# A change to a kernel

A Trainium2 kernel in Tile for eight cores. Each change is traced through the code before it is run; then its result is given, and at the end why.

## The inputs

From the reference program:

~~~python
D_MODEL = 2048
BATCH = 1
SEQ = 512
DEPTH = 2
N_EVEN = (DEPTH + 1) // 2
N_ODD = DEPTH // 2
W_A = D_MODEL // 2
W_B = D_MODEL // 2
HEAD_DIM = 64
CONV_A = 3
CONV_B = 31
W_C = D_MODEL
POOL_WINDOWS = (2, 4, 8, 16)
N_POOL_GROUPS = len(POOL_WINDOWS)
G_C = W_C // N_POOL_GROUPS
EVEN_IN = 4 * W_A + 3 * W_B
ODD_IN = 2 * W_C
EPS = 1e-6
kernel_name = "hybrid_shortconv_conformer_pool_sandwich"
_drawn_inputs = setup_float32
def setup_float32(seed: int = 0) -> dict:
    key = jax.random.key(0)
    ks = jax.random.split(key, 24)
    f32 = jnp.float32
    def nrm(k, shape, scale):
        return jax.random.normal(k, shape, f32) * scale
    def gain(k, shape):
        return 1.0 + 0.05 * jax.random.normal(k, shape, f32)
    return {
        "x": jax.random.normal(ks[0], (BATCH, SEQ, D_MODEL), f32),
        "e_norm_pre": gain(ks[1], (N_EVEN, D_MODEL)),
        "e_norm_post": gain(ks[2], (N_EVEN, D_MODEL)),
        "e_w_in": nrm(ks[3], (N_EVEN, D_MODEL, EVEN_IN), D_MODEL ** -0.5),
        "e_a_conv": nrm(ks[4], (N_EVEN, CONV_A, W_A), CONV_A ** -0.5),
        "e_b_conv": nrm(ks[5], (N_EVEN, CONV_B, W_B), CONV_B ** -0.5),
        "e_b_conv_bias": nrm(ks[6], (N_EVEN, W_B), 0.02),
        "e_b_ln_g": gain(ks[7], (N_EVEN, W_B)),
        "e_b_ln_b": nrm(ks[8], (N_EVEN, W_B), 0.02),
        "e_w_out": nrm(ks[9], (N_EVEN, W_A + W_B, D_MODEL), (W_A + W_B) ** -0.5),
        "o_norm_pre": gain(ks[10], (N_ODD, D_MODEL)),
        "o_norm_post": gain(ks[11], (N_ODD, D_MODEL)),
        "o_w_in": nrm(ks[12], (N_ODD, D_MODEL, ODD_IN), D_MODEL ** -0.5),
        "o_c_w": nrm(ks[13], (N_ODD, N_POOL_GROUPS, G_C, G_C), G_C ** -0.5),
        "o_c_b": nrm(ks[14], (N_ODD, N_POOL_GROUPS, G_C), 0.02),
        "o_c_scale": gain(ks[15], (N_ODD, W_C)),
        "o_w_out": nrm(ks[16], (N_ODD, W_C, D_MODEL), W_C ** -0.5),
    }
def setup_float32(seed=0):
    import zlib
    import numpy as np
    out = dict(_drawn_inputs(seed))
    spreads = {}
    factors = {'e_b_conv_bias': 3.101, 'e_b_ln_b': 6.75}
    for name, (base, spread) in spreads.items():
        noise = np.random.default_rng([zlib.crc32(name.encode()), seed]).standard_normal(out[name].shape)
        drawn = base * np.exp(spread * noise) if base else spread * noise
        out[name] = __import__('jax').numpy.asarray(drawn.astype(out[name].dtype))
    for name, factor in factors.items():
        out[name] = (out[name] * factor).astype(out[name].dtype)
    return out
def setup_inputs():
    return {k: jnp.asarray(v).astype(jnp.bfloat16) for k, v in setup_float32(0).items()}
~~~

## The kernel

This version passes the check below.

~~~python
import contextlib
import ml_dtypes
import numpy as np
from concourse import mybir
import concourse.bass as bass
from concourse.libnrt import PhysicalAddress
from concourse.replica_groups import get_dma_mask_from_physical, logical_to_physical_core_id
AF = mybir.ActivationFunctionType
ALU = mybir.AluOpType
AX = mybir.AxisListType
ALL = ("core_a", "core_b", "hbm")
EPS = 1e-6
D = 2048
WB = 1024
def input_shard_spec():
    return {
        "x": (None, ALL, None),
        "e_norm_post": (None, ALL),
        "e_a_conv": (None, None, ALL),
        "e_b_conv": (None, None, ALL),
        "e_b_conv_bias": (None, ALL),
        "e_b_ln_g": (None, ALL),
        "e_b_ln_b": (None, ALL),
        "e_w_out": (None, None, ALL),
        "o_norm_pre": (None, ALL),
        "o_norm_post": (None, ALL),
        "o_c_w": (None, ("core_a", "core_b"), None, "hbm"),
        "o_c_b": (None, ("core_a", "core_b"), "hbm"),
        "o_c_scale": (None, ALL),
        "o_w_out": (None, None, ALL),
    }
def pool_bands():
    i, o = np.arange(128)[:, None], np.arange(128)[None, :]
    out = np.zeros((4, 128, 3, 128), np.float32)
    for g in range(4):
        w = 2 << g
        inside = ((i <= o) & (o - i < w)).astype(np.float32)
        out[g, :, 0] = inside / w - (i == o)
        out[g, :, 1] = (o - (i - 128) < w).astype(np.float32) / w
        out[g, :, 2] = inside / np.minimum(o + 1, w) - (i == o)
    return out.astype(ml_dtypes.bfloat16)
def tap_masks():
    k = np.arange(32)[:, None]
    shift, step = k % 4 == np.arange(4)[None, :], k // 4 == np.arange(8)[None, :]
    return np.concatenate([shift, step], 1).astype(ml_dtypes.bfloat16)
def kernel(tc, ins, outs):
    nc = tc.nc
    bf = mybir.dt.bfloat16
    f32 = mybir.dt.float32
    i32 = mybir.dt.int32
    x, out = ins["x"], outs[0]
    PSUM = bass.MemoryType.PSUM
    ET = mybir.EngineType
    SYNC = mybir.DependencyInfo(mybir.DependencyClass.Sync, mybir.DependencyReason.DATA)
    def after(inst, other):
        tc.add_manual_dep(inst.ins, other.ins.name, SYNC, reason="pace")
    with (
        tc.tile_pool(name="sb", bufs=1) as P,
        tc.tile_pool(name="wk", bufs=2) as W,
        tc.tile_pool(name="pacc", bufs=4, space=PSUM) as PA,
        tc.tile_pool(name="ptr", bufs=2, space=PSUM) as PT,
        tc.tile_pool(name="pms", bufs=2, space=PSUM) as PM,
    ):
        xt = P.tile([128, 4, 256], bf, name="xt")
        hT = [P.tile([128, 8, 4, 64], bf, name=f"hT{i}") for i in range(4)]
        w0 = [P.tile([128, 16, 128], bf, name=f"w0_{b}") for b in range(7)]
        wo0 = P.tile([128, 16, 256], bf, name="wo0")
        w1 = [P.tile([128, 16, 256], bf, name=f"w1_{b}") for b in range(2)]
        cw = P.tile([128, 4, 256], bf, name="cw")
        wo1 = P.tile([128, 16, 256], bf, name="wo1")
        xo = P.tile([128, 4, 256], bf, name="xo")
        gp0 = P.tile([128, 256], bf, name="gp0")
        gp1 = P.tile([128, 256], bf, name="gp1")
        g0r = P.tile([16, 128], bf, name="g0r")
        prm = P.tile([8, 128], bf, name="prm")
        prl = P.tile([8, 128], bf, name="prl")
        wr = P.tile([32, 128], bf, name="wr")
        tapm = P.tile([32, 12], bf, name="tapm")
        uA = [P.tile([128, 8, 256], bf, name=f"uA{h}") for h in range(2)]
        uB = [P.tile([128, 8, 256], bf, name=f"uB{h}") for h in range(2)]
        h1 = [P.tile([128, 8, 2, 128], bf, name=f"h1_{q}") for q in range(4)]
        pp = [P.tile([128, 2, 128], bf, name=f"pp{q}") for q in range(4)]
        band = P.tile([128, 3, 128], bf, name="band")
        u1 = [hT[q].rearrange("p r k t -> p (r k t)") for q in range(4)]
        u1 = [t.rearrange("p (r c t) -> p r c t", r=8, c=2) for t in u1]
        orx = [P.tile([128, 8, 256], bf, name=f"orx{q}") for q in range(4)]
        lnr = [P.tile([128, 8, 4], f32, name=f"lnr{h}") for h in range(2)]
        ysr = [P.tile([128, 8, 4], f32, name=f"ysr{q}") for q in range(4)]
        zsr = [P.tile([128, 8, 1], f32, name=f"zsr{q}") for q in range(4)]
        warm = P.tile([128, 1], f32, name="warm")
        nc.vector.memset(warm[:], 0.0)
        nc.vector.memset(wr[:], 0.0)
        nc.vector.memset(prm[:], 0.0)
        nc.vector.memset(prl[:], 0.0)
        dma = nc.sync.dma_start
        xr = x[0].rearrange("t (k j c) -> j t k c", j=2, k=4)
        dma(out=xt[0:64], in_=xr[0])
        nc.scalar.dma_start(out=xt[64:128], in_=xr[1])
        pid = nc.partition_id()
        nc.scalar.activation(warm[:], warm[:], AF.Silu)
        nc.scalar.dma_start(out=g0r[:], in_=ins["e_norm_pre"][0].rearrange("(k p) -> k p", p=128))
        nc.scalar.dma_start(out=wr[0:31], in_=ins["e_b_conv"][0])
        wv = ins["e_w_in"][0].rearrange("(k p) (b n) -> p k b n", p=128, b=7)
        AX_, AB_, AC_, AZ_, BV_, BG_, BZ_ = range(7)
        def load_w0(b, k0, k1):
            return dma(out=w0[b][:, k0:k1], in_=wv[:, k0:k1, b, bass.ds(pid * 128, 128)])
        load_w0(BG_, 0, 8)
        load_w0(BG_, 8, 16)
        load_w0(BV_, 0, 4)
        gated = [load_w0(BV_, k, k + 4) for k in (4, 8, 12)]
        paced = gated[1:]
        for b in (AX_, AC_, BZ_, AZ_, AB_):
            n = 4 if b in (AX_, AC_, AB_) else 8
            for k in range(0, 16, n):
                paced.append(load_w0(b, k, k + n))
        ln_gate = paced[13]
        wo0v = ins["e_w_out"][0].rearrange("(k p) n -> p k n", p=128)
        w1v = ins["o_w_in"][0].rearrange("(k p) (b n) -> p k b n", p=128, b=2)
        wo1v = ins["o_w_out"][0].rearrange("(k p) n -> p k n", p=128)
        for k0 in (8, 12, 0, 4):
            paced.append(dma(out=wo0[:, k0 : k0 + 4], in_=wo0v[:, k0 : k0 + 4]))
        for b in range(2):
            for k0 in (0, 4, 8, 12):
                paced.append(
                    dma(out=w1[b][:, k0 : k0 + 4], in_=w1v[:, k0 : k0 + 4, b, bass.ds(pid * 256, 256)])
                )
        cwv = ins["o_c_w"][0, 0].rearrange("(j k p) n -> p j k n", p=128, j=2)
        for j in range(2):
            paced.append(dma(out=cw[:, 2 * j : 2 * j + 2], in_=cwv[:, bass.ds((pid + j) % 2, 1)]))
        bands = nc.inline_tensor(pool_bands(), name="pool_bands")
        paced.append(dma(out=band[:], in_=bands[bass.ds(pid // 2, 1)]))
        for k0 in (0, 4, 8, 12):
            paced.append(dma(out=wo1[:, k0 : k0 + 4], in_=wo1v[:, k0 : k0 + 4]))
        for i in range(4, len(paced)):
            after(paced[i], paced[i - (4 if i < 18 else 3)])
        last_loads = paced[-4:]
        st_gate = paced[27]
        ident = P.tile([128, 128], bf, name="ident")
        ones = P.tile([128, 256], bf, name="ones")
        mhalf = P.tile([128, 2], f32, name="mhalf")
        nc.vector.memset(ones[:], 1.0)
        nc.vector.memset(mhalf[:], -0.5)
        def consts():
            nc.gpsimd.affine_select(
                out=ident[:], in_=ones[:, 0:128], pattern=[[-1, 128]], compare_op=ALU.is_equal,
                fill=0.0, base=0, channel_multiplier=1,
            )
        def pw(dst, src):
            nc.gpsimd.tensor_tensor(out=dst, in0=src, in1=mhalf[0 : src.shape[0], 0 : src.shape[1]], op=ALU.pow)
        g0c = P.tile([128, 16], f32, name="g0c")
        xg = P.tile([128, 4, 4, 64], bf, name="xg")
        hx = [P.tile([128, 4, 64], bf, name=f"hx{i}") for i in range(4)]
        pair = P.tile([128, 64], f32, name="pair")
        def xnorm():
            pp = PM.tile([128, 512], f32, name="pm")
            pg = PM.tile([128, 512], f32, name="pm")
            nc.tensor.matmul(pg[:, 0:16], lhsT=g0r[:], rhs=ident[0:16, 0:16], start=True, stop=True)
            nc.vector.tensor_tensor(out=pair[:], in0=ident[:, 0:64], in1=ident[:, 64:128], op=ALU.add)
            ss = P.tile([128, 2], f32, name="ss")
            junk = [P.tile([128, 2, 256], bf, name=f"junk{i}") for i in range(2)]
            nc.scalar.activation(junk[0][:], xt[:, 0:2], AF.Square, scale=D ** -0.5, accum_out=ss[:, 0:1])
            nc.vector.tensor_tensor_reduce(
                out=junk[1][:], in0=xt[:, 2:4], in1=xt[:, 2:4], op0=ALU.mult, op1=ALU.add,
                scale=1.0 / D, scalar=0.0, accum_out=ss[:, 1:2],
            )
            nc.vector.tensor_copy(g0c[:], pg[:, 0:16])
            ps = [PT.tile([128, 8, 64], f32, name="pT").rearrange("p a b -> p (a b)") for _ in range(2)]
            def tp(i):
                for kk in range(2):
                    nc.tensor.matmul(
                        ps[i // 2][:, (2 * (i % 2) + kk) * 128 :][:, 0:128], lhsT=xt[:, i, kk * 128 : kk * 128 + 128],
                        rhs=ident[:], start=True, stop=True,
                    )
            tp(0)
            nc.tensor.matmul(pp[0:64, 16:18], lhsT=pair[:], rhs=ss[:], start=True, stop=True)
            tp(1)
            tp(2)
            tp(3)
            wp = PA.tile([128, 512], f32, name="acc")
            warmup(wp, 3)
            ms = P.tile([64, 1], f32, name="ms")
            nc.vector.tensor_scalar(
                out=ms[:], in0=pp[0:64, 16:17], scalar1=pp[0:64, 17:18], scalar2=EPS, op0=ALU.add, op1=ALU.add
            )
            r = P.tile([64, 1], f32, name="r0")
            pw(r[:], ms[:])
            dr = P.tile([64, 64], bf, name="dr")
            def gain(i):
                nc.vector.tensor_tensor(
                    out=xg[:, i].rearrange("p (j k) t -> p k j t", j=2),
                    in0=ps[i // 2][:, (i % 2) * 256 : (i % 2) * 256 + 256].rearrange("p (k j t) -> p k j t", k=2, j=2),
                    in1=g0c[:, 4 * i : 4 * i + 4].rearrange("p (j k) -> p k j", j=2).unsqueeze(3).to_broadcast([128, 2, 2, 64]),
                    op=ALU.mult,
                )
            def scale(i):
                last = nc.vector.tensor_tensor(
                    out=hx[i][:], in0=xg[:, i], in1=pp[:, 64:128].unsqueeze(1).to_broadcast([128, 4, 64]), op=ALU.mult
                )
                bcast(
                    hT[i].rearrange("p r k t -> p r (k t)"), hx[i].rearrange("p k t -> p (k t)"),
                    "R p f -> S p R f", hT[i][:],
                )
                if i:
                    after(gated[i - 1], last)
            gain(0)
            nc.vector.tensor_scalar(out=dr[:], in0=ident[0:64, 0:64], scalar1=r[:, 0:1], scalar2=None, op0=ALU.mult)
            nc.tensor.matmul(pp[:, 64:128], lhsT=ones[0:64, 0:128], rhs=dr[:], start=True, stop=True)
            gain(1)
            scale(0)
            scale(1)
            warmup(wp, 14)
            gain(2)
            scale(2)
            gain(3)
            scale(3)
        psends = {}
        osends = {}
        def bits(arm, r, target):
            me = arm.logical - arm.logical % 8
            return get_dma_mask_from_physical(
                logical_to_physical_core_id(me + r), logical_to_physical_core_id(me + target)
            )
        def xswap():
            s = sem()
            for arm in tc.SwitchCoreId([ET.Pool], n=128):
                r = arm.logical % 8
                dst = xo[64 * (r % 2) : 64 * (r % 2) + 64, r // 2]
                due = 0
                for c in [(r + i) % 8 for i in range(1, 9)]:
                    src = xt[64 * (c % 2) : 64 * (c % 2) + 64, c // 2]
                    if c == r:
                        nc.gpsimd.tensor_copy(dst, src)
                        continue
                    mask = bits(arm, r, c)
                    pa = PhysicalAddress.from_phys(logical_to_physical_core_id(arm.logical - r + c))
                    cc.remote_dma(
                        dst, src, remote_sem=s, pid=pa.pnc, routing_id=pa.rid, dma_engine_mask=mask, local_sem=psent
                    )
                    psends[arm.logical] = psends.get(arm.logical, 0) + mask.bit_count()
                    due += bits(arm, c, r).bit_count()
                arrived.append(cc.wait_inc(s, due, acquire=[xo[:]]))
        def warmup(wp, n):
            for i in range(n):
                nc.tensor.matmul(wp[:, 0:256], lhsT=ident[:], rhs=ones[:], start=True, stop=True)
        rows, todo = {}, []
        def param_loads():
            nrow = 0
            load = nc.gpsimd.dma_start
            load(out=tapm[:], in_=nc.inline_tensor(tap_masks(), name="tap_masks")[:, :])
            for name, ap in (
                ("bbias", ins["e_b_conv_bias"][:, :]),
                ("aconv", ins["e_a_conv"][0]),
                ("lng", ins["e_b_ln_g"][:, :]),
                ("lnb", ins["e_b_ln_b"][:, :]),
                ("g1", ins["o_norm_pre"][0].rearrange("(k p) -> k p", p=128)),
                ("cb", ins["o_c_b"][0, 0].rearrange("(k p) -> k p", p=128)),
                ("cs", ins["o_c_scale"][0].rearrange("(k p) -> k p", p=128)),
            ):
                n = ap.shape[0]
                rows[name] = nrow
                dst = prm if nrow < 5 else prl
                todo.append((dst[nrow % 5 if nrow < 5 else nrow - 5 :][0:n, :], ap))
                nrow += n
            for dst, ap in todo[:3]:
                load(out=dst, in_=ap)
        def mid_param_loads():
            for dst, ap in todo[3:]:
                nc.gpsimd.dma_start(out=dst, in_=ap)
        def late_param_loads():
            nc.gpsimd.dma_start(out=gp0[:], in_=ins["e_norm_post"][0].partition_broadcast(128))
            nc.gpsimd.dma_start(out=gp1[:], in_=ins["o_norm_post"][0].partition_broadcast(128))
        pc = P.tile([128, 8], f32, name="pc")
        pcl = P.tile([128, 8], f32, name="pcl")
        wcol = P.tile([128, 32], bf, name="wcol")
        sel = P.tile([128, 32], bf, name="sel")
        wst = P.tile([128, 32, 32], bf, name="wst")
        wm = P.tile([32, 4, 4, 32], bf, name="wm")
        def tap_rows():
            for c in range(4):
                nc.vector.tensor_tensor(
                    out=wm[:, c], in0=wr[:, 32 * c : 32 * c + 32].unsqueeze(1).to_broadcast([32, 4, 32]),
                    in1=tapm[:, 0:4].unsqueeze(2).to_broadcast([32, 4, 32]), op=ALU.mult,
                )
            for s in range(4):
                nc.vector.tensor_scalar(
                    out=sel[32 * s : 32 * s + 32], in0=ident[32 * s : 32 * s + 32, 32 * s : 32 * s + 32],
                    scalar1=0.5, scalar2=None, op0=ALU.mult,
                )
        def params():
            pp = PM.tile([128, 512], f32, name="pm")
            for c in range(4):
                nc.tensor.matmul(
                    pp[:, 8 * c : 8 * c + 8], lhsT=wm[:, c].rearrange("k s m -> k (s m)"), rhs=tapm[:, 4:12],
                    start=True, stop=True,
                )
            nc.tensor.matmul(pp[:, 32:40], lhsT=prm[:], rhs=ident[0:8, 0:8], start=True, stop=True)
            nc.vector.tensor_copy(wcol[:], pp[:, 0:32])
            nc.vector.tensor_copy(pc[:], pp[:, 32:40])
            nc.vector.tensor_tensor(
                out=wst[:], in0=sel[:].unsqueeze(1).to_broadcast([128, 32, 32]),
                in1=wcol[:].unsqueeze(2).to_broadcast([128, 32, 32]), op=ALU.mult,
            )
        def late_params():
            pp = PM.tile([128, 512], f32, name="pm")
            nc.tensor.matmul(pp[:, 0:8], lhsT=prl[:], rhs=ident[0:8, 0:8], start=True, stop=True)
            nc.vector.tensor_copy(pcl[:], pp[:, 0:8])
        def col(name, i=0):
            c = rows[name] + i
            return pc[:, c : c + 1] if c < 5 else pcl[:, c - 5 : c - 4]
        yst = [P.tile([128, 4], f32, name=f"yst{q}") for q in range(4)]
        def xstat():
            for q in range(4):
                jk = W.tile([128, 256], bf, name="jk")
                nc.scalar.activation(jk[:], xo[:, q], AF.Square, scale=D ** -0.5, accum_out=yst[q][:, 3:4])
        glu = P.tile([128, 30 + 512], bf, name="glu")
        acx = P.tile([128, 2 + 512], bf, name="acx")
        nc.vector.memset(glu[:, 0:30], 0.0)
        nc.vector.memset(acx[:, 0:2], 0.0)
        im = [P.tile([128, 4, 284], bf, name=f"im{h}") for h in range(2)]
        for t in im:
            nc.vector.memset(t[96:128, :, 280:284], 0.0)
        def im2col(h):
            for c in range(4):
                eng = nc.gpsimd if c == 3 else nc.vector
                for s in range(4):
                    n = 284 if s < 3 else 283
                    eng.tensor_copy(
                        im[h][32 * s : 32 * s + 32, c, 0:n],
                        glu[32 * c : 32 * c + 32, 256 * h + s : 256 * h + s + n],
                    )
        ths = {}
        def gat(h, pg):
            ths[h] = P.tile([128, 256], bf, name=f"th{h}")
            nc.scalar.activation(ths[h][:], pg[:, 0:256], AF.Tanh, scale=0.5)
        def val(h, pv):
            nc.vector.scalar_tensor_tensor(
                out=glu[:, 30 + 256 * h : 286 + 256 * h], in0=ths[h][:], scalar=1.0, in1=pv[:, 0:256],
                op0=ALU.add, op1=ALU.mult,
            )
        cbt = [P.tile([128, 256], bf, name=f"cb{h}") for h in range(2)]
        def convB(h):
            ps = PA.tile([128, 512], f32, name="acc")
            for j in range(8):
                for c in range(4):
                    nc.tensor.matmul(
                        ps[32 * c : 32 * c + 32, 0:256], lhsT=wst[:, 8 * c + j], rhs=im[h][:, c, 4 * j : 4 * j + 256],
                        start=(j == 0), stop=(j == 7), tile_position=(0, 32 * c),
                    )
            sq = P.tile([128, 256], bf, name="sq", bufs=2)
            nc.scalar.activation(cbt[h][:], ps[:, 0:256], AF.Identity, bias=col("bbias"))
            nc.scalar.activation(sq[:], ps[:, 0:256], AF.Square, bias=col("bbias"))
            return sq
        def lnstat(h, sq):
            pst = PM.tile([128, 512], f32, name="pm")
            for tt in range(2):
                sl = slice(tt * 128, tt * 128 + 128)
                nc.tensor.matmul(pst[:, tt : tt + 1], lhsT=cbt[h][:, sl], rhs=ones[:, 0:1], start=True, stop=True)
                nc.tensor.matmul(pst[:, 2 + tt : 3 + tt], lhsT=sq[:, sl], rhs=ones[:, 0:1], start=True, stop=True)
            st = P.tile([128, 4], f32, name=f"lst{h}")
            i = nc.vector.tensor_copy(st[:], pst[:, 0:4])
            if h == 0:
                after(ln_gate, i)
            bcast(lnr[h][:], st[:], "R p f -> S p R f", lnr[h][:])
        def sum8(dst, src):
            nc.vector.tensor_reduce(out=dst, in_=src.rearrange("p r f -> p f r"), axis=AX.X, op=ALU.add)
        def lnscal(h):
            sm = W.tile([128, 4], f32, name="lsm")
            sum8(sm[:], lnr[h][:])
            mu = W.tile([128, 2], f32, name="lmu")
            nc.vector.tensor_scalar(out=mu[:], in0=sm[:, 0:2], scalar1=1.0 / WB, scalar2=None, op0=ALU.mult)
            ex = W.tile([128, 2], f32, name="lex")
            nc.vector.tensor_scalar(
                out=ex[:], in0=sm[:, 2:4], scalar1=1.0 / WB, scalar2=EPS, op0=ALU.mult, op1=ALU.add
            )
            m2 = W.tile([128, 2], f32, name="lm2")
            nc.vector.tensor_tensor(out=m2[:], in0=mu[:], in1=mu[:], op=ALU.mult)
            var = W.tile([128, 2], f32, name="lvar")
            nc.vector.tensor_tensor(out=var[:], in0=ex[:], in1=m2[:], op=ALU.subtract)
            nc.vector.tensor_scalar(out=var[:], in0=var[:], scalar1=EPS, scalar2=None, op0=ALU.max)
            a = W.tile([128, 2], f32, name="la")
            pw(a[:], var[:])
            b = W.tile([128, 2], f32, name="lb")
            nc.vector.scalar_tensor_tensor(
                out=b[:], in0=mu[:], scalar=-1.0, in1=a[:], op0=ALU.mult, op1=ALU.mult
            )
            dg = P.tile([128, 2, 2, 128], bf, name="ldg", bufs=2)
            for tt in range(2):
                for i, s in enumerate((a, b)):
                    nc.vector.tensor_scalar(
                        out=dg[:, i, tt], in0=ident[:], scalar1=s[:, tt : tt + 1], scalar2=None, op0=ALU.mult
                    )
            return dg
        def lnapply(h, dg, sbz):
            pb = PM.tile([128, 512], f32, name="pm")
            for i in range(2):
                nc.tensor.matmul(
                    pb[:, i * 256 : i * 256 + 256], lhsT=ones[:, 0:128], rhs=dg[:, i].rearrange("p t f -> p (t f)"),
                    start=True, stop=True,
                )
            t1 = P.tile([128, 256], f32, name="lt1", bufs=2)
            nc.vector.tensor_tensor(out=t1[:], in0=cbt[h][:], in1=pb[:, 0:256], op=ALU.mult)
            nc.vector.tensor_tensor(out=t1[:], in0=t1[:], in1=pb[:, 256:512], op=ALU.add)
            sy = P.tile([128, 256], bf, name="lsy", bufs=2)
            nc.scalar.activation(sy[:], t1[:], AF.Silu, scale=col("lng"), bias=col("lnb"))
            ub = P.tile([128, 256], bf, name=f"ub{h}")
            nc.vector.tensor_tensor(out=ub[:], in0=sy[:], in1=sbz[:], op=ALU.mult)
            bcast(uB[h][:], ub[:], "R p f -> S p R f", uB[h][:])
        def mm0(h, b, ks=range(16), ps=None):
            if ps is None:
                ps = PA.tile([128, 512], f32, name="acc")
            for k in ks:
                nc.tensor.matmul(
                    ps[:, 0:256].rearrange("p (r t) -> p r t", r=4), lhsT=w0[b][:, k], rhs=hT[k // 4][:, 4 * h : 4 * h + 4, k % 4],
                    start=(k == 0), stop=(k == 15),
                )
            return ps
        def silu_of(ps, name):
            t = P.tile([128, 256], bf, name=name, bufs=2)
            nc.scalar.activation(t[:], ps[:, 0:256], AF.Silu)
            return t
        saz = {}
        axs = {}
        def ax(h, ps):
            axs[h] = P.tile([128, 256], bf, name="axs", bufs=2)
            nc.scalar.copy(axs[h][:], ps[:, 0:256])
        def ac(h):
            ps = mm0(h, AC_)
            nc.vector.tensor_tensor(
                out=acx[:, 2 + 256 * h : 258 + 256 * h], in0=ps[:, 0:256], in1=axs[h][:], op=ALU.mult
            )
        def az(h):
            saz[h] = silu_of(mm0(h, AZ_), "saz")
        czs = {}
        cas = [P.tile([128, 256], f32, name=f"ca{h}") for h in range(2)]
        def aconv(h):
            for j in range(3):
                src = acx[:, 256 * h + j : 256 * h + j + 256]
                if j == 0:
                    nc.vector.tensor_scalar(out=cas[h][:], in0=src, scalar1=col("aconv"), scalar2=None, op0=ALU.mult)
                else:
                    nc.vector.scalar_tensor_tensor(
                        out=cas[h][:], in0=src, scalar=col("aconv", j), in1=cas[h][:], op0=ALU.mult, op1=ALU.add
                    )
        def acz(h):
            czs[h] = P.tile([128, 256], bf, name="cz", bufs=2)
            nc.vector.tensor_tensor(out=czs[h][:], in0=cas[h][:], in1=saz[h][:], op=ALU.mult)
        def ab(h, ps):
            ua = P.tile([128, 256], bf, name=f"ua{h}")
            nc.vector.tensor_tensor(out=ua[:], in0=ps[:, 0:256], in1=czs[h][:], op=ALU.mult)
            bcast(uA[h][:], ua[:], "R p f -> S p R f", uA[h][:])
        def bz(h):
            return silu_of(mm0(h, BZ_), "sbz")
        ygt = {}
        lps = {}
        def l0mm(q, ks):
            h, tt = q // 2, q % 2
            if q not in lps:
                lps[q] = PA.tile([128, 512], f32, name="acc")
            for k in ks:
                src = uA[h][:, k] if k < 8 else uB[h][:, k - 8]
                nc.tensor.matmul(
                    lps[q][:, 0:256], lhsT=src[:, tt * 128 : tt * 128 + 128], rhs=wo0[:, k],
                    start=(k == 8), stop=(k == 7),
                )
        B_ROWS, A_ROWS = range(8, 16), range(8)
        def l0st1(q):
            ps = lps[q]
            yg = P.tile([128, 256], bf, name=f"yg{q}")
            ygt[q] = yg
            nc.vector.tensor_tensor(out=yg[:], in0=ps[:, 0:256], in1=gp0[:], op=ALU.mult)
            jk = W.tile([128, 256], bf, name="jk")
            nc.scalar.activation(jk[:], ps[:, 0:256], AF.Square, scale=D ** -0.5, accum_out=yst[q][:, 0:1])
        def l0st2(q):
            st, yg = yst[q], ygt[q]
            jk2 = W.tile([128, 256], bf, name="jk2")
            nc.vector.tensor_tensor_reduce(
                out=jk2[:], in0=yg[:], in1=xo[:, q], op0=ALU.mult, op1=ALU.add,
                scale=2.0 / D, scalar=0.0, accum_out=st[:, 1:2],
            )
            jk3 = W.tile([128, 256], bf, name="jk3")
            i = nc.scalar.activation(jk3[:], yg[:], AF.Square, scale=D ** -0.5, accum_out=st[:, 2:3])
            if q == 0:
                after(st_gate, i)
            bcast(ysr[q][:], st[:], "R p f -> S p R f", ysr[q][:])
        x1 = [P.tile([128, 256], bf, name=f"x1_{q}") for q in range(4)]
        vn = [P.tile([128, 256], bf, name=f"vn{q}") for q in range(4)]
        r1s, sms, r2s, es = {}, {}, {}, {}
        def h1a(q):
            sm = sms[q] = P.tile([128, 4], f32, name=f"ysm{q}")
            sum8(sm[:], ysr[q][:])
            ms = W.tile([128, 1], f32, name="yms")
            nc.vector.tensor_scalar(out=ms[:], in0=sm[:, 0:1], scalar1=EPS, scalar2=None, op0=ALU.add)
            r1s[q] = P.tile([128, 1], f32, name=f"yr1_{q}")
            pw(r1s[q][:], ms[:])
            rec = W.tile([128, 1], f32, name="yrec")
            nc.vector.reciprocal(rec[:], ms[:])
            e = es[q] = P.tile([128, 1], f32, name=f"ye{q}")
            nc.vector.scalar_tensor_tensor(
                out=e[:], in0=sm[:, 2:3], scalar=rec[:, 0:1], in1=sm[:, 3:4], op0=ALU.mult, op1=ALU.add
            )
        def h1b(q):
            b = W.tile([128, 1], f32, name="yb")
            nc.vector.scalar_tensor_tensor(
                out=b[:], in0=sms[q][:, 1:2], scalar=r1s[q][:, 0:1], in1=es[q][:], op0=ALU.mult, op1=ALU.add
            )
            nc.vector.tensor_scalar(out=b[:], in0=b[:], scalar1=0.0, scalar2=EPS, op0=ALU.max, op1=ALU.add)
            r2s[q] = P.tile([128, 1], f32, name=f"yr2_{q}")
            pw(r2s[q][:], b[:])
        hps, dgs = {}, {}
        def h1g(q):
            dg = dgs[q] = W.tile([128, 128], bf, name="ydg")
            nc.vector.tensor_scalar(out=dg[:], in0=ident[:], scalar1=r2s[q][:, 0:1], scalar2=None, op0=ALU.mult)
        def h1m(q):
            hps[q] = [PT.tile([128, 8, 64], f32, name="pT").rearrange("p a b -> p (a b)") for _ in range(2)]
            for c in range(2):
                o = hps[q][c][:, 0:128]
                cs = slice(c * 128, c * 128 + 128)
                nc.tensor.matmul(o, lhsT=x1[q][:, cs], rhs=dgs[q][:], start=True, stop=True)
        def h1d(q):
            h, qq = q // 2, q % 2
            ps = hps[q]
            hs = P.tile([128, 2, 128], bf, name=f"hs{q}")
            nc.scalar.mul(hs[:, 0], ps[0][:, 0:128], col("g1", 0))
            nc.vector.tensor_scalar(out=hs[:, 1], in0=ps[1][:, 0:128], scalar1=col("g1", 1), scalar2=None, op0=ALU.mult)
            bcast(h1[q][:], hs[:], "R p c f -> S p R c f", h1[q][:])
        def h1e(q):
            nc.vector.scalar_tensor_tensor(
                out=x1[q][:], in0=ygt[q][:], scalar=r1s[q][:, 0:1], in1=xo[:, q], op0=ALU.mult, op1=ALU.add
            )
        def vmm(q, ks=range(16), ps=None):
            if ps is None:
                ps = PA.tile([128, 512], f32, name="acc")
            for k in ks:
                nc.tensor.matmul(
                    ps[:, 0:256], lhsT=h1[q][:, k // 2, k % 2], rhs=w1[0][:, k], start=(k == 0), stop=(k == 15)
                )
            if ks[-1] != 15:
                return ps
            i = nc.scalar.copy(vn[q][:], ps[:, 0:256])
            if q == 1:
                for load in last_loads:
                    after(load, i)
        pds = {}
        def send(arm, r, target, dst, src, s):
            if target == r:
                return 0
            phys = logical_to_physical_core_id(arm.logical - r + target)
            pa = PhysicalAddress.from_phys(phys)
            mask = get_dma_mask_from_physical(arm.pa.phys, phys)
            cc.remote_dma(
                dst, src, remote_sem=s, pid=pa.pnc, routing_id=pa.rid, dma_engine_mask=mask, local_sem=psent
            )
            return mask.bit_count()
        def pool(q):
            ps = PM.tile([128, 512], f32, name="pm")
            for c in range(2):
                o = ps[:, c * 128 : c * 128 + 128]
                cs = slice(c * 128, c * 128 + 128)
                nc.tensor.matmul(o, lhsT=vn[q][:, cs], rhs=band[:, 2 if q == 0 else 0], start=True, stop=(q == 0))
                if q:
                    nc.tensor.matmul(o, lhsT=vn[q - 1][:, cs], rhs=band[:, 1], start=False, stop=True)
            pd = pds[q] = P.tile([128, 2, 128], bf, name=f"pd{q}")
            nc.vector.tensor_copy(pd[:].rearrange("p c f -> p (c f)"), ps[:, 0:256])
            s = sem()
            for arm in tc.SwitchCoreId([ET.Pool], n=128):
                r = arm.logical % 8
                n = send(arm, r, r ^ 1, pp[q][:], pd[:], s)
                arrived.append(cc.wait_inc(s, n, acquire=[pp[q][:]]))
        zst = {}
        zps = {}
        def zmm(q, c):
            if c == 0:
                zst[q] = P.tile([128, 2, 128], bf, name=f"zs{q}")
                zps[q] = PA.tile([128, 512], f32, name="acc")
            ps, zs = zps[q], zst[q]
            for k in range(16):
                nc.tensor.matmul(
                    ps[:, c * 128 : c * 128 + 128], lhsT=w1[1][:, k, c * 128 : c * 128 + 128],
                    rhs=h1[q][:, k // 2, k % 2], start=(k == 0), stop=(k == 15),
                )
            if c == 1:
                nc.scalar.activation(zs[:].rearrange("p c f -> p (c f)"), ps[:, 0:256], AF.Silu)
                for i in range(2):
                    nc.scalar.mul(zs[:, i], zs[:, i], col("cs", i))
        def gmm(q):
            us = P.tile([128, 2, 128], bf, name=f"us{q}")
            ps = PM.tile([128, 512], f32, name="pm")
            for c in range(2):
                o = ps[:, c * 128 : c * 128 + 128]
                for k in range(4):
                    src = pds[q] if k < 2 else pp[q]
                    nc.tensor.matmul(
                        o, lhsT=cw[:, k, c * 128 : c * 128 + 128], rhs=src[:, k % 2],
                        start=(k == 0), stop=(k == 3),
                    )
            for c in range(2):
                nc.vector.scalar_tensor_tensor(
                    out=us[:, c], in0=ps[:, c * 128 : c * 128 + 128], scalar=col("cb", c), in1=zst[q][:, c],
                    op0=ALU.add, op1=ALU.mult,
                )
            bcast(u1[q][:], us[:], "R p c f -> S p R c f", u1[q][:])
        y1g, yps, zrs = {}, {}, {}
        def l1mm(q):
            ps = yps[q] = PA.tile([128, 512], f32, name="acc")
            for k in range(16):
                nc.tensor.matmul(
                    ps[:, 0:256], lhsT=u1[q][:, k // 2, k % 2], rhs=wo1[:, k], start=(k == 0), stop=(k == 15)
                )
        def l1sq(q):
            ps = yps[q]
            st = P.tile([128, 1], f32, name=f"zst{q}")
            jk = W.tile([128, 256], bf, name="jk")
            nc.scalar.activation(jk[:], ps[:, 0:256], AF.Square, scale=D ** -0.5, accum_out=st[:, 0:1])
            bcast(zsr[q][:], st[:], "R p f -> S p R f", zsr[q][:])
        def l1yg(q):
            yg = y1g[q] = P.tile([128, 256], f32, name=f"y1g{q}")
            nc.vector.tensor_tensor(out=yg[:], in0=yps[q][:, 0:256], in1=gp1[:], op=ALU.mult)
        def l1r(q):
            sm = W.tile([128, 1], f32, name="zsm")
            jk = W.tile([128, 8], f32, name="zjk")
            nc.vector.tensor_tensor_reduce(
                out=jk[:], in0=zsr[q].rearrange("p r f -> p (r f)"), in1=ones[:, 0:8], op0=ALU.mult, op1=ALU.add,
                scale=1.0, scalar=EPS, accum_out=sm[:],
            )
            zrs[q] = W.tile([128, 1], f32, name="zr")
            if q < 2:
                pw(zrs[q][:], sm[:])
            else:
                root = W.tile([128, 1], f32, name="zroot")
                nc.scalar.activation(root[:], sm[:], AF.Sqrt)
                nc.vector.reciprocal(zrs[q][:], root[:])
        def l1fin(q):
            r = zrs[q]
            o = orx[q][:, 0]
            nc.vector.scalar_tensor_tensor(
                out=o, in0=y1g[q][:], scalar=r[:, 0:1], in1=x1[q][:], op0=ALU.mult, op1=ALU.add
            )
        def l1send(q):
            o = orx[q][:, 0]
            parts = (1, 1, 2, 4)[q]
            step = 128 // parts
            sems = [sem() for _ in range(parts)]
            for arm in tc.SwitchCoreId([ET.Pool, ET.SP], n=128):
                rank = arm.logical % 8
                n = 0
                for i, s in enumerate(sems):
                    p = slice(i * step, i * step + step)
                    n += send(arm, rank, 0, orx[q][p, rank], o[p], s)
                assert n == parts * (0 if rank == 0 else 16 if rank < 4 else 8)
                osends[arm.logical] = osends.get(arm.logical, 0) + n
                if rank == 0:
                    for i, s in enumerate(sems):
                        p = slice(i * step, i * step + step)
                        arrived.append(cc.wait_inc(s, 3 * 16 + 4 * 8, acquire=[orx[q][p]]))
                        dma(
                            out=out[0, q * 128 + i * step : q * 128 + i * step + step, :].rearrange(
                                "p (r f) -> p r f", r=8
                            ),
                            in_=orx[q][p],
                        )
                if q == 3:
                    cc.wait_inc(
                        psent, psends[arm.logical] + osends[arm.logical] + 4 * 16,
                        acquire_for_writing=[t[:] for t in pds.values()], block_collective=True,
                    )
        S = []
        arrived = []
        with tc.collective(
            replica_groups=[list(range(8))],
            shared_outs=[t[:] for g in (hT, uA, uB, h1, pp, orx, lnr, ysr, zsr) for t in g]
            + [xo[:]],
            sems=41,
        ) as cc:
            pool_sems = list(cc.sems)
            def sem():
                S.append(pool_sems[len(S)])
                return S[-1]
            sent = sem()
            psent = sem()
            sources = []
            def bcast(dst, src, pattern, whole, form="repeat"):
                s = sem()
                cc.remote_dma_broadcast_einops(dst, src, remote_sem=s, local_sem=sent, **{form: pattern})
                sources.append(src)
                arrived.append(cc.wait_inc(s, 16, acquire=[whole]))
            def settle():
                stop = nc.sync.nop(nofuse=True)
                for m in arrived:
                    after(stop, m)
                arrived.clear()
            with tc.manual_schedule(engines={ET.PE, ET.DVE, ET.Activation, ET.Pool}):
                consts()
                param_loads()
                xnorm()
                mid_param_loads()
                tap_rows()
                g, v = [None, None], [None, None]
                for i in range(4):
                    ks = range(4 * i, 4 * i + 4)
                    for h in range(2):
                        g[h] = mm0(h, BG_, ks, g[h])
                    if i == 1:
                        params()
                    for h in range(2):
                        v[h] = mm0(h, BV_, ks, v[h])
                for h in range(2):
                    gat(h, g[h])
                for h in range(2):
                    val(h, v[h])
                    im2col(h)
                xswap()
                g = [None, None]
                for k in range(0, 16, 4):
                    for h in range(2):
                        g[h] = mm0(h, AX_, range(k, k + 4), g[h])
                for h in range(2):
                    ax(h, g[h])
                sq0 = convB(0)
                ac(0)
                lnstat(0, sq0)
                aconv(0)
                ac(1)
                sq1 = convB(1)
                ps = mm0(0, BZ_)
                dg0 = lnscal(0)
                late_param_loads()
                sbz0 = silu_of(ps, "sbz")
                lnstat(1, sq1)
                aconv(1)
                ps = mm0(0, AZ_, range(8))
                late_params()
                lnapply(0, dg0, sbz0)
                saz[0] = silu_of(mm0(0, AZ_, range(8, 16), ps), "saz")
                xstat()
                dg1 = lnscal(1)
                acz(0)
                ab(0, mm0(0, AB_))
                sbz1 = bz(1)
                lnapply(1, dg1, sbz1)
                az(1)
                acz(1)
                l0mm(0, B_ROWS)
                l0mm(0, A_ROWS)
                l0st1(0)
                l0st2(0)
                ab(1, mm0(1, AB_))
                h1a(0)
                h1b(0)
                h1e(0)
                l0mm(1, B_ROWS)
                l0mm(1, A_ROWS)
                l0st1(1)
                h1g(0)
                l0st2(1)
                l0mm(2, B_ROWS)
                h1m(0)
                h1d(0)
                l0mm(3, B_ROWS)
                l0mm(2, A_ROWS)
                h1a(1)
                h1b(1)
                h1e(1)
                l0st1(2)
                h1g(1)
                l0st2(2)
                l0mm(3, A_ROWS)
                l0st1(3)
                l0st2(3)
                ps = vmm(0, range(6))
                h1m(1)
                h1d(1)
                vmm(0, range(6, 16), ps)
                h1a(2)
                h1b(2)
                h1e(2)
                zmm(0, 0)
                h1g(2)
                h1a(3)
                zmm(0, 1)
                h1m(2)
                h1d(2)
                h1b(3)
                h1e(3)
                h1g(3)
                pool(0)
                vmm(1)
                h1m(3)
                h1d(3)
                zmm(1, 0)
                pool(1)
                zmm(1, 1)
                gmm(0)
                vmm(2)
                gmm(1)
                vmm(3)
                pool(2)
                l1mm(0)
                l1sq(0)
                l1yg(0)
                pool(3)
                zmm(2, 0)
                zmm(2, 1)
                l1r(0)
                l1fin(0)
                settle()
                l1send(0)
                gmm(2)
                zmm(3, 0)
                zmm(3, 1)
                gmm(3)
                nc.scalar.activation(warm[:], warm[:], AF.Sqrt)
                l1mm(1)
                l1sq(1)
                l1yg(1)
                l1mm(2)
                l1r(1)
                l1fin(1)
                l1sq(2)
                settle()
                l1send(1)
                l1yg(2)
                l1mm(3)
                l1r(2)
                l1fin(2)
                settle()
                l1send(2)
                l1sq(3)
                l1yg(3)
                l1r(3)
                l1fin(3)
                arrived.append(
                    cc.wait_inc(
                        sent, len(sources) * nc.gpsimd.remote_dma_broadcast_local_sem_inc,
                        acquire_for_writing=sources, block_collective=True,
                    )
                )
                settle()
                l1send(3)
~~~

## The check

Each version is built for the chip and then run in the instruction-level simulator with its race detector on. The run must end, and the outputs must be finite and agree with the reference within bounds. A version can fail by a data race, a semaphore race, a deadlock, NaN or inf, wrong values, a read of memory that it has not written, or a refusal by the build. The simulator fills memory that was never written with NaN and refuses most reads of bytes that still belong to an earlier tile. Tile gives a tile its slot at its first write; tiles of one tag take their slots in the order in which the code first writes them, while other ready work may be reordered; a deadlock over slots is found when the kernel is built.

## Change 1, to the kernel above

~~~diff
--- before.py
+++ after.py
@@ -639,17 +639,22 @@
             o = orx[q][:, 0]
             parts = (1, 1, 2, 4)[q]
             step = 128 // parts
-            sems = [sem() for _ in range(parts)]
+            sems = [sem() for _ in range(parts)] if q < 3 else [sem() for _ in range(7)]
             for arm in tc.SwitchCoreId([ET.Pool, ET.SP], n=128):
                 rank = arm.logical % 8
                 n = 0
-                for i, s in enumerate(sems):
+                if q == 3 and rank:
+                    n += send(arm, rank, 0, orx[q][:, rank], o, sems[rank-1])
+                for i, s in enumerate(sems if q < 3 else []):
                     p = slice(i * step, i * step + step)
                     n += send(arm, rank, 0, orx[q][p, rank], o[p], s)
-                assert n == parts * (0 if rank == 0 else 16 if rank < 4 else 8)
+                if q < 3: assert n == parts * (0 if rank == 0 else 16 if rank < 4 else 8)
                 osends[arm.logical] = osends.get(arm.logical, 0) + n
                 if rank == 0:
-                    for i, s in enumerate(sems):
+                    for i in (1,2,3,4,5,6,7,0) if q == 3 else []:
+                        if i: arrived.append(cc.wait_inc(sems[i-1], 16 if i < 4 else 8, acquire=[orx[q][:, i]]))
+                        dma(out=out[0, q * 128 : q * 128 + 128, i * 256 : i * 256 + 256], in_=orx[q][:, i])
+                    for i, s in enumerate(sems if q < 3 else []):
                         p = slice(i * step, i * step + step)
                         arrived.append(cc.wait_inc(s, 3 * 16 + 4 * 8, acquire=[orx[q][p]]))
                         dma(
@@ -669,7 +674,7 @@
             replica_groups=[list(range(8))],
             shared_outs=[t[:] for g in (hT, uA, uB, h1, pp, orx, lnr, ysr, zsr) for t in g]
             + [xo[:]],
-            sems=41,
+            sems=44,
         ) as cc:
             pool_sems = list(cc.sems)
             def sem():
~~~

### Trace

1. Hunks in order.
- `sems`: for q = 3 seven semaphores are taken in place of four; q < 3 unchanged.
- Sending: for q = 3 each nonzero rank makes one send of `o` (128 partitions) into `orx[3][:, rank]` with `sems[rank-1]`; the partition-sliced loop runs over an empty list; the assert is limited to q < 3.
- Receiving at rank 0: for q = 3 a loop over `(1,2,3,4,5,6,7,0)` with one wait per sender and one output DMA per column block; the row-part loop becomes empty.
- `sems=41` becomes `sems=44`.

2. Does the semaphore pool match? `sem()` returns `pool_sems[len(S)]`, so one call too many is an index error. Calls are `sent` and `psent`, 2. `bcast`: hT 4, lnr 2, uB 2, uA 2, ysr 4, h1 4, u1 4, zsr 4, which is 26. `xswap` takes 1 and `pool` takes 4. `l1send` took 1+1+2+4 = 8, and 2+26+1+4+8 = 41, the old constant. The new `l1send` takes 1+1+2+7 = 11, so 44. The pool is used exactly. Beside the 256 hardware semaphores on the core, of which some are reserved, three more is a small step; the printed lines show no tighter limit.

3. Is the list built once per call or once per arm? `sems = ...` stands before `for arm in tc.SwitchCoreId(...)`, so all 128 arms share the same seven names. Sender and receiver therefore mean the same semaphore index. Rank 1 uses `sems[0]`, rank 4 `sems[3]`, rank 7 `sems[6]`; rank 0 is kept out by `if q == 3 and rank`, so index -1 is never used. At rank 0, `sems[i-1]` for i = 1, 4, 7 gives 0, 3, 6, the same pairing; i = 0 is guarded by `if i:`.

4. Do the wait values equal the increments? `send` returns `mask.bit_count()`, and the old assert `n == parts * (0 if rank == 0 else 16 if rank < 4 else 8)` held per send for every arm: 16 for ranks 1 to 3, 8 for ranks 4 to 7. That assert still runs at q = 0, 1, 2, and the mask depends only on the arm and target, not on q or the shape. The new waits are `16 if i < 4 else 8`: i = 1 waits 16, i = 4 waits 8, i = 7 waits 8. The old sum 3*16 + 4*8 = 80 is the same set of senders. Each semaphore has one sender and one DMA, and the wait is for its full count.

5. Can a partial count pass a wait early? The Trainium skill says, for the DMA semaphore, that only the full count means the data has landed, and that two DMAs in flight sharing one semaphore can fill each other's count. Here each of the seven semaphores carries exactly one DMA, so no other increment can meet the wait. That closes the semaphore question; the arrangement is even stricter than the old one, where seven senders summed into one.

6. Local completion. `psent` is raised by each send through `local_sem=psent`. The last wait is `psends[arm.logical] + osends[arm.logical] + 4 * 16`. At q = 3, `osends` gets n = 16 for rank 2, where it formerly got 64. Total for rank 2 is 16 + 16 + 32 + 16 = 80; sends made are 1, 1, 2, 1 of 16 each, also 80. For rank 6: 8 + 8 + 16 + 8 = 40. Rank 0: 0 and no output sends. The wait can be met and cannot be met early. It also keeps the source `o` alive until its read is done.

7. Shapes and operands of the send. `orx[q]` is [128, 8, 256] bf16; `orx[q][:, rank]` is [128, 256], and `o = orx[q][:, 0]` is [128, 256]. At q = 0, `parts` = 1 and `p = slice(0, 128)`, so the same full-height send already occurs with `orx[0][0:128, rank]`. The remote write lands at 512*rank bytes into the row, columns 1 to 7, never column 0 of core 0.

8. Output DMA. For i = 1: `out[0, 384:512, 256:512]` from `orx[3][:, 1]`, both [128, 256]. For i = 4: columns 1024:1280. For i = 7: 1792:2048. Last, i = 0: columns 0:256. The eight blocks cover 2048 columns once, rows 384 to 511. The old mapping `(r f) -> p r f` with f = 256 put block r at r*256, the same place. Each DMA is on `nc.sync` with 512-byte runs over 128 partitions; legal dtype, no cast.

9. Is each output DMA ordered after the data it reads? For i = 1 to 7 the wait carries `acquire=[orx[q][:, i]]` and the DMA reads exactly `orx[q][:, i]`, so the tracked dependency is on the same bytes. Waiting for i = 2 does not claim bytes that the DMA of i = 1 reads: column blocks are disjoint per partition. For i = 0 there is no wait; is column 0 then written first? `l1fin(3)` writes `o = orx[q][:, 0]` through `nc.vector.scalar_tensor_tensor`, traced before `l1send(3)`, and the DMA reads the same bytes of that tile, an ordinary tracked read after write. No peer writes column 0 at core 0. Nothing is read unwritten.

10. Does dropping column 0 from the acquired region free the waits in a harmful way? Formerly the acquire also overlapped the vector write. Now a wait depends only on the remote data. An earlier start of a wait could block its queue only if something the senders need comes later on core 0. The senders' q = 3 data needs `zsr[3]`, broadcast in `l1sq(3)`, which is traced before `l1r(3)` and before the block; `ET.Pool` is under `manual_schedule`, so that broadcast precedes the switch in program order. At the nonzero ranks the sends need only their own `l1fin(3)`. There is no cycle.

11. Does the wait order 1 to 7 matter? Each sender sends without waiting on core 0, so a late rank 1 only delays the later outputs. No deadlock follows.

12. What goes with the removed loop? The old waits for q = 3 had been appended to `arrived`, but no `settle()` follows `l1send(3)`, so nothing used them. The settles before it see the q < 3 entries unchanged.

13. DRAM writes. The eight DMAs write disjoint columns of rows 384 to 511; q = 0 to 2 write rows below 384. No two overlap, so their lack of FIFO completion does no harm.

14. Weighing: the semaphore count closes at 44, each wait equals its sole sender's increments, and `psent` totals follow `n`. The riskiest new access is the i = 0 output read without a wait, closed by `l1fin(3)` writing `orx[q][:, 0]` locally. The residual risk is an unseen builder rule on acquiring partial columns. The forecast is a pass.

Verdict before the run: it passes the check (chance of passing: 90 in 100).

### Result

The version passed the check.

## Why change 1 passed

A near version read memory that it had not written, or went out of bounds:

~~~text
concourse.bass_interp.WorkerFailure: Worker process crashed during simulation: 1 (exit code 1)
Worker 1 raised RuntimeError: Attempt to read data for sbuf tensor orx3_150 (id: 47) accessed memory that's partially uninitialized
~~~

From that version to this one:

~~~diff
--- before.py
+++ after.py
@@ -640,17 +640,22 @@
             parts = (1, 1, 2, 4)[q]
             step = 128 // parts
-            sems = [sem() for _ in range(parts)]
+            sems = [sem() for _ in range(parts)] if q < 3 else [sem() for _ in range(7)]
             for arm in tc.SwitchCoreId([ET.Pool, ET.SP], n=128):
                 rank = arm.logical % 8
                 n = 0
-                for i, s in enumerate(sems):
+                if q == 3 and rank:
+                    n += send(arm, rank, 0, orx[q][:, rank], o, sems[rank-1])
+                for i, s in enumerate(sems if q < 3 else []):
                     p = slice(i * step, i * step + step)
-                    if q < 3 or rank in (1,2,3):
-                        n += send(arm, rank, 0, orx[q][p, rank], o[p], s)
+                    n += send(arm, rank, 0, orx[q][p, rank], o[p], s)
+                if q < 3: assert n == parts * (0 if rank == 0 else 16 if rank < 4 else 8)
                 osends[arm.logical] = osends.get(arm.logical, 0) + n
                 if rank == 0:
-                    for i, s in enumerate(sems):
+                    for i in (1,2,3,4,5,6,7,0) if q == 3 else []:
+                        if i: arrived.append(cc.wait_inc(sems[i-1], 16 if i < 4 else 8, acquire=[orx[q][:, i]]))
+                        dma(out=out[0, q * 128 : q * 128 + 128, i * 256 : i * 256 + 256], in_=orx[q][:, i])
+                    for i, s in enumerate(sems if q < 3 else []):
                         p = slice(i * step, i * step + step)
-                        arrived.append(cc.wait_inc(s, 3 * 16 + 4 * 8 if q < 3 else sum(16 if r < 4 else 8 for r in (1,2,3)), acquire=[orx[q][p]]))
+                        arrived.append(cc.wait_inc(s, 3 * 16 + 4 * 8, acquire=[orx[q][p]]))
                         dma(
                             out=out[0, q * 128 + i * step : q * 128 + i * step + step, :].rearrange(
@@ -670,5 +675,5 @@
             shared_outs=[t[:] for g in (hT, uA, uB, h1, pp, orx, lnr, ysr, zsr) for t in g]
             + [xo[:]],
-            sems=41,
+            sems=44,
         ) as cc:
             pool_sems = list(cc.sems)
~~~

The easiest place to break was the set of columns that core 0 reads back for q = 3. The passing version sends once from every nonzero rank: `if q == 3 and rank:` with `sems[rank-1]`. Core 0 announces `cc.wait_inc(sems[i-1], 16 if i < 4 else 8, acquire=[orx[q][:, i]])` and then reads exactly `orx[q][:, i]`. Without `block_collective=True`, `wait_inc` executes nothing by itself; this core's later accesses to the acquired buffer wait. The acquired bytes and the bytes read agree for i = 1 to 7. Column 0 needs no wait, because `l1fin(3)` writes it locally.

The near version sent for q = 3 only under `if q < 3 or rank in (1,2,3):`. Its wait was lowered to match, 3*16 = 48, so it could be met. Yet it acquired `orx[q][p]` and its output DMA took all eight columns. Columns 4 to 7 of `orx[3]` had no writer, which fits the message's "partially uninitialized" for `orx3_150`. The only reads of `orx[3]` are the sends of column 0, which `l1fin(3)` has written, and core 0's output DMAs, so the read named is one of those DMAs. The message supplies the failure and the code supplies the rule: a met count proves only that the announced senders landed, not that every byte read has a sender.

On a chip. No chip run of this version is shown, and a pass in the simulator leaves that open.

The trace in hindsight. Right; steps 3, 4, 8 and 9 decided it. Step 6: "It also keeps the source `o` alive" is false: `acquire_for_writing` lists `pds.values()` only; `o` survives because nothing rewrites it. Step 10: "could block its queue" is false: these waits lack `block_collective`, execute nothing and hold no engine. Its "the sends need only their own `l1fin(3)`" is false too: the wait on `sent`, traced just before `l1send(3)` with `block_collective=True`, holds those sends until the core's own broadcasts are counted, which adds no cycle. Step 11: "sends without waiting on core 0" is false: `l1fin(3)` needs `zsr[3]`, whose count of 16 is 8 senders times 2, core 0 included. Step 12: "nothing used them" is false of the old waits: their output DMAs depended on them through `acquire=[orx[q][p]]`; only the `arrived` entries went unused. The recounts 41, 44, 80 and 40 hold. The pass settles step 14's doubt about acquiring partial columns in the checker.

To carry over. When a gather's sends and waits are regrouped, check for each column the output DMA reads that some core sends it or writes it locally, besides checking that each announced count equals its senders' increments.
